# A change to a kernel

A Trainium2 kernel in raw Bass for eight cores. Each change is traced through the code before it is run; then its result is given, and at the end why.

## The reference

~~~python
import math
import numpy as np
import jax
import jax.numpy as jnp
from jax import lax
D_MODEL = 1024
BATCH = 8
SEQ = 2048
DEPTH = 1
CHUNK = 64
HEAD_DIM = 64
D_FF = 2816
EPS = 1e-6
NEG_INF = -1e30
H_A = 8
KV_A = 2
G_A = H_A // KV_A
WINDOW_A = 128
BACK_A = WINDOW_A // CHUNK
H_B = 8
BACK_B = 8
REL_CLIP = 128
N_REL = 2 * REL_CLIP + 1
QA = H_A * HEAD_DIM
KVA = KV_A * HEAD_DIM
QB = H_B * HEAD_DIM
D_IN = QA + 2 * KVA + 3 * QB
SPLITS = (QA, QA + KVA, QA + 2 * KVA, QA + 2 * KVA + QB, QA + 2 * KVA + 2 * QB)
D_MIX = QA + QB
N_MOD = 9
kernel_name = "hybrid_chunk_causal_swa_sink_relbias_macaron"
def rms_norm(x, g):
    x32 = x.astype(jnp.float32)
    y = x32 * lax.rsqrt(jnp.mean(x32 * x32, axis=-1, keepdims=True) + EPS)
    return y.astype(x.dtype) * g
def swiglu(h, w_gate, w_up, w_down):
    return (jax.nn.silu(h @ w_gate) * (h @ w_up)) @ w_down
def chunk_band(t, n_back):
    b, s, h, d = t.shape
    n = s // CHUNK
    tc = t.reshape(b, n, CHUNK, h, d)
    tp = jnp.pad(tc, ((0, 0), (n_back, 0), (0, 0), (0, 0), (0, 0)))
    return jnp.concatenate([tp[:, j:j + n] for j in range(n_back + 1)], axis=2)
def band_distance(n_back):
    i = jnp.arange(CHUNK, dtype=jnp.int32)[:, None]
    j = jnp.arange((n_back + 1) * CHUNK, dtype=jnp.int32)[None, :]
    return n_back * CHUNK + i - j
def band_valid(n_chunks, n_back):
    kc = (jnp.arange(n_chunks, dtype=jnp.int32)[:, None] - n_back
          + jnp.arange((n_back + 1) * CHUNK, dtype=jnp.int32)[None, :] // CHUNK)
    return kc >= 0
def band_attention(q, k_band, v_band, bias, valid, sink):
    scale = q.shape[-1] ** -0.5
    s = jnp.einsum('bnqhgd,bnshd->bnhgqs', q, k_band).astype(jnp.float32) * scale
    s = jnp.where(valid[None, :, None, None, None, :], s + bias[None, None], NEG_INF)
    if sink is None:
        p = jax.nn.softmax(s, axis=-1)
    else:
        sk = sink.astype(jnp.float32)[None, None, :, :, None, None]
        m = jnp.maximum(jnp.max(s, axis=-1, keepdims=True), sk)
        e = jnp.exp(s - m)
        p = e / (jnp.sum(e, axis=-1, keepdims=True) + jnp.exp(sk - m))
    return jnp.einsum('bnhgqs,bnshd->bnqhgd', p.astype(v_band.dtype), v_band)
def alibi_slopes(n_heads):
    return jnp.asarray(np.array([2.0 ** (-8.0 * (i + 1) / n_heads) for i in range(n_heads)], dtype=np.float32))
def hybrid_mixer(h, w_in, b_in, sinks_a, rel_bias_b, g_grp_a, g_grp_b, w_out, b_out):
    b, s, _ = h.shape
    n = s // CHUNK
    proj = h @ w_in + b_in
    qa, ka, va, qb, kb, vb = jnp.split(proj, SPLITS, axis=-1)
    qa = qa.reshape(b, n, CHUNK, KV_A, G_A, HEAD_DIM)
    ka_band = chunk_band(ka.reshape(b, s, KV_A, HEAD_DIM), BACK_A)
    va_band = chunk_band(va.reshape(b, s, KV_A, HEAD_DIM), BACK_A)
    dist_a = jnp.abs(band_distance(BACK_A)).astype(jnp.float32)
    bias_a = (-alibi_slopes(H_A)[:, None, None] * dist_a[None]).reshape(KV_A, G_A, CHUNK, -1)
    oa = band_attention(qa, ka_band, va_band, bias_a, band_valid(n, BACK_A),
                        sinks_a.reshape(KV_A, G_A)).reshape(b, s, QA)
    qb = qb.reshape(b, n, CHUNK, H_B, 1, HEAD_DIM)
    kb_band = chunk_band(kb.reshape(b, s, H_B, HEAD_DIM), BACK_B)
    vb_band = chunk_band(vb.reshape(b, s, H_B, HEAD_DIM), BACK_B)
    rel_idx = jnp.clip(band_distance(BACK_B), -REL_CLIP, REL_CLIP) + REL_CLIP
    bias_b = rel_bias_b.astype(jnp.float32)[:, rel_idx][:, None]
    ob = band_attention(qb, kb_band, vb_band, bias_b, band_valid(n, BACK_B), None).reshape(b, s, QB)
    y = jnp.concatenate([rms_norm(oa, g_grp_a), rms_norm(ob, g_grp_b)], axis=-1)
    return y @ w_out + b_out
def sandwich(x, y_fn, g_pre, g_post, shift, scale, gate, weight):
    h = rms_norm(x, g_pre) * (1.0 + scale[:, None, :]) + shift[:, None, :]
    y = rms_norm(y_fn(h), g_post)
    return x + weight * gate[:, None, :] * y
def setup_inputs(seed: int = 0) -> dict:
    key = jax.random.key(seed)
    ks = jax.random.split(key, 32)
    f32 = jnp.float32
    def w(k, shape, fan_in, mult=1.0):
        return jax.random.normal(k, shape, f32) * (mult * fan_in ** -0.5)
    def gain(k, n):
        return 1.0 + 0.05 * jax.random.normal(k, (DEPTH, n), f32)
    def bias(k, n):
        return 0.02 * jax.random.normal(k, (DEPTH, n), f32)
    return {
        "x": jax.random.normal(ks[0], (BATCH, SEQ, D_MODEL), f32),
        "c": jax.random.normal(ks[1], (BATCH, D_MODEL), f32),
        "w_ada": w(ks[2], (DEPTH, D_MODEL, N_MOD * D_MODEL), D_MODEL, 0.3),
        "b_ada": bias(ks[3], N_MOD * D_MODEL),
        "g_pre_ffn1": gain(ks[4], D_MODEL),
        "w_gate1": w(ks[5], (DEPTH, D_MODEL, D_FF), D_MODEL),
        "w_up1": w(ks[6], (DEPTH, D_MODEL, D_FF), D_MODEL),
        "w_down1": w(ks[7], (DEPTH, D_FF, D_MODEL), D_FF),
        "g_post_ffn1": gain(ks[8], D_MODEL),
        "g_pre_mix": gain(ks[9], D_MODEL),
        "w_in": w(ks[10], (DEPTH, D_MODEL, D_IN), D_MODEL),
        "b_in": bias(ks[11], D_IN),
        "sinks_a": jax.random.normal(ks[12], (DEPTH, H_A), f32),
        "rel_bias_b": 0.5 * jax.random.normal(ks[13], (DEPTH, H_B, N_REL), f32),
        "g_grp_a": gain(ks[14], QA),
        "g_grp_b": gain(ks[15], QB),
        "w_out": w(ks[16], (DEPTH, D_MIX, D_MODEL), D_MIX),
        "b_out": bias(ks[17], D_MODEL),
        "g_post_mix": gain(ks[18], D_MODEL),
        "g_pre_ffn2": gain(ks[19], D_MODEL),
        "w_gate2": w(ks[20], (DEPTH, D_MODEL, D_FF), D_MODEL),
        "w_up2": w(ks[21], (DEPTH, D_MODEL, D_FF), D_MODEL),
        "w_down2": w(ks[22], (DEPTH, D_FF, D_MODEL), D_FF),
        "g_post_ffn2": gain(ks[23], D_MODEL),
    }
def reference(x, c, w_ada, b_ada, g_pre_ffn1, w_gate1, w_up1, w_down1, g_post_ffn1,
              g_pre_mix, w_in, b_in, sinks_a, rel_bias_b, g_grp_a, g_grp_b, w_out, b_out,
              g_post_mix, g_pre_ffn2, w_gate2, w_up2, w_down2, g_post_ffn2):
    bsz = c.shape[0]
    for l in range(DEPTH):
        mod = (jax.nn.silu(c) @ w_ada[l] + b_ada[l]).reshape(bsz, N_MOD, D_MODEL)
        x = sandwich(x, lambda h: swiglu(h, w_gate1[l], w_up1[l], w_down1[l]),
                     g_pre_ffn1[l], g_post_ffn1[l], mod[:, 0], mod[:, 1], mod[:, 2], 0.5)
        x = sandwich(x, lambda h: hybrid_mixer(h, w_in[l], b_in[l], sinks_a[l], rel_bias_b[l],
                                               g_grp_a[l], g_grp_b[l], w_out[l], b_out[l]),
                     g_pre_mix[l], g_post_mix[l], mod[:, 3], mod[:, 4], mod[:, 5], 1.0)
        x = sandwich(x, lambda h: swiglu(h, w_gate2[l], w_up2[l], w_down2[l]),
                     g_pre_ffn2[l], g_post_ffn2[l], mod[:, 6], mod[:, 7], mod[:, 8], 0.5)
    return x
~~~

## The kernel

This version passes the check below. Parts that the changes do not touch are left out, as marked.

~~~python
import numpy as np
from contextlib import ExitStack
import concourse.bass as bass
import concourse.mybir as mybir
from concourse.bass_utils import run_bass_kernel_spmd
F32 = mybir.dt.float32
BF16 = mybir.dt.bfloat16
AF = mybir.ActivationFunctionType
ALU = mybir.AluOpType
D = 1024
SEQ = 2048
DFF = 2816
NJ = DFF // 128
TPH = 8
NSLOT = 3
NFIRST = 7
EPS = 1e-6
NEGM = -30000.0
ENGS = ('pe', 'act', 'dve', 'pool', 'sp')
EST = {'pe': 0.2, 'act': 0.62, 'dve': 0.68, 'pool': 0.6, 'sp': 0.1}
LAT = 0.2
class Sched:
    def __init__(self):
        self.ops = {e: [] for e in ENGS}
        self.cnt = {}
        self.last_w = {}
        self.readers = {}
        self.known = {e: {} for e in ENGS}
        self.reg_prev = {}
        self.reg_cur = {}
        self.restart()
    def restart(self):
        self.t = {e: 0.0 for e in ENGS}
        self.tdma = 0.0
        self.tw = {}
        self.tr = {}
    def avail(self, eng, reads, writes):
        t = 0.0
        for k in list(reads) + list(writes):
            e, f = self.tw.get(k, (eng, 0.0))
            t = max(t, f + (0.0 if e == eng else LAT))
        for k in writes:
            for e, f in self.tr.get(k, {}).items():
                t = max(t, f + (0.0 if e == eng else LAT))
        return t
    def model(self, eng, reads, writes, dma, cost):
        t0 = max(self.t[eng], self.avail(eng, reads, writes))
        if dma is None:
# ... lines 49 to 64 left out
    def phase(self, region):
        prev = self.reg_prev.setdefault(region, {})
        cur = self.reg_cur.setdefault(region, {})
        if cur:
            self.reg_prev[region] = dict(cur)
            self.reg_cur[region] = {}
    def _need(self, eng, ev, needs):
        key, val = ev
        if self.known[eng].get(key, 0) >= val:
            return
        if needs.get(key, 0) < val:
            needs[key] = val
    def op(self, eng, fn, reads=(), writes=(), dma=None, regions=(), cost=None):
        self.model(eng, reads, writes, dma, cost)
        needs = {}
        own = ('E', eng)
        for r in reads:
            ev = self.last_w.get(r)
            if ev is not None:
                if eng == 'pe' and ev[0] == own:
                    continue
                self._need(eng, ev, needs)
        strict = eng != 'pe'
        for w in writes:
            ev = self.last_w.get(w)
            if ev is not None and (strict or ev[0] != own):
                self._need(eng, ev, needs)
            for ev in self.readers.get(w, ()):
                if strict or ev[0] != own:
                    self._need(eng, ev, needs)
        for rg in regions:
            for k, v in self.reg_prev.get(rg, {}).items():
                if k != own:
                    self._need(eng, (k, v), needs)
        for k, v in needs.items():
            self.known[eng][k] = v
        if dma is None:
            key, inc = own, 1
        else:
            key, inc = ('D', dma), 16
        val = self.cnt.get(key, 0) + inc
        self.cnt[key] = val
        ev = (key, val)
        for w in writes:
            self.last_w[w] = ev
            self.readers[w] = []
        for r in reads:
            lst = self.readers.setdefault(r, [])
            lst[:] = [e for e in lst if e[0] != key]
            lst.append(ev)
        for rg in regions:
            cur = self.reg_cur.setdefault(rg, {})
            cur[key] = max(cur.get(key, 0), val)
        self.ops[eng].append((sorted(needs.items(), key=str), fn, key, inc))
        return ev
def _win_perm():
    QA0, KA0, VA0, QB0, KB0, VB0 = 0, 512, 640, 768, 1280, 1792
    idx = []
    for g in range(4):
        for kv in range(2):
            h = kv * 4 + g
            idx += list(range(QA0 + h * 64, QA0 + (h + 1) * 64))
    idx += list(range(QB0, QB0 + 512)) + list(range(KB0, KB0 + 512)) + list(range(VB0, VB0 + 512))
    idx += list(range(KA0, KA0 + 128)) + list(range(VA0, VA0 + 128))
    return np.array(idx, dtype=np.int64)
HORDER = [0, 1, 2, 3, 4, 5, 6, 7]
# ... lines 131 to 151 left out
def build_nc(stage=3, dbg=False):
    nc = bass.Bass("TRN2", target_bir_lowering=False)
    def din(name, shape, dt=F32):
        return nc.dram_tensor(name, list(shape), dt, kind="ExternalInput")
# ... lines 156 to 174 left out
    out_d = nc.dram_tensor("out", [SEQ, D], F32, kind="ExternalOutput").ap()
    ggd = nc.dram_tensor("gg_rows", [3, 8, 128], F32, kind="Internal").ap()
    es = ExitStack()
    def sb(name, shape, dt):
        return es.enter_context(nc.sbuf_tensor(name, list(shape), dt))
    X = sb("X", [128, TPH, D], F32)
    HT = sb("HT", [128, 8, 1024], BF16)
    R1 = sb("R1", [128, 11264], F32)
    R2 = sb("R2", [128, 11264], F32)
    RING = sb("RING", [128, NSLOT, 8, 512], BF16)
    KAP = sb("KAP", [128, 512], BF16)
    KBP = sb("KBP", [128, 4, 512], BF16)
    VAP = sb("VAP", [128, 4, 130], BF16)
    VBP = sb("VBP", [128, 4, 520], BF16)
    GG = sb("GG", [128, 1024], F32)
    EA = sb("EA", [128, 2, 8, 128], BF16)
    EB = sb("EB", [128, 4, 8, 128], BF16)
    QPX = sb("QPX", [128, 1024], BF16)
    XH = sb("XH", [128, 2, 1024], F32)
    SG = sb("SG", [128, 2, 512], F32)
    COLA = sb("COLA", [128, 80], F32)
    COLB = sb("COLB", [128, 69], F32)
    MODT = COLA[:, 0:72]
    GMOD = sb("GMOD", [128, 3, 8], F32)
    IDENT = sb("IDENT", [128, 128], F32)
    IDENTB = sb("IDENTB", [128, 128], BF16)
    YB = sb("YB", [128, 1024], BF16)
    GC = sb("GC", [128, 8], F32)
    SC = sb("SC", [128, 8], BF16)
    NHALF = sb("NHALF", [128, 2], F32)
    EXPS = sb("EXPS", [128, 8], F32)
    EPSC = sb("EPSC", [128, 1], F32)
    SINK = sb("SINK", [128, 8], F32)
    ST = sb("ST", [128, 128], F32)
    BHL = sb("BHL", [128, 1664], BF16)
    ONES = sb("ONES", [128, 128], BF16)
    PSALL = es.enter_context(nc.psum_tensor("psall", [128, 8, 512], F32))
    PS = [PSALL[:, i, :] for i in range(8)]
    PSB = PSALL[:].bitcast(BF16)
    GT = YB[0:8, 0:256].bitcast(F32)
    JNK = SG[:].bitcast(BF16)[:, 0, :]
    VECA = R2[0:80, 2048:2176]
    VECB = R2[0:69, 2304:2432]
    BROW0 = R2[0:1, 0:1664]
    XHB = XH[:].bitcast(BF16)
    R1b = R1[:].bitcast(BF16)
    R2b = R2[:].bitcast(BF16)
    RINGF = RING[:].bitcast(F32).rearrange("p s k c -> p s (k c)")
    SG1B = SG[:].bitcast(BF16)[:, 1, :]
    WOUT = R1b[:, 14336:22528].rearrange("p (i k c) -> p i k c", i=2, c=512)
    ADAB = [(R1b[:, 3072:7168], range(6, 14), 0), (R1b[:, 11264:15360], range(0, 8), 1),
            (R1b[:, 7168:11264], range(14, 22), 0), (R1b[:, 18432:22528], range(14, 22), 1)]
    ADAB = [(a.rearrange("p (k c) -> p k c", c=512), [("AT", j, tb) for j in js]) for a, js, tb in ADAB]
    AT = R1b.rearrange("p (b j t) -> p b j t", b=2, t=512)
    R1R = ("R1lo", "R1hi")
    WD = R2b.rearrange("p (j t) -> p j t", t=1024)
    QAT = R2b[:, 0:4096].rearrange("p (g t) -> p g t", t=1024)
    QBT = R2b[:, 4096:8192].rearrange("p (g t) -> p g t", t=1024)
    KBT = R2b[:, 8192:12288].rearrange("p (g t) -> p g t", t=1024)
    KAT = R2b[:, 12288:13312]
    VA = R2b[:, 13312:14352].rearrange("p (t e) -> p t e", e=130)
    VB = R2b[:, 14352:18512].rearrange("p (t e) -> p t e", e=520)
    NPT = 6
    PT = [R1b[:, 11264 + i * 512:11264 + (i + 1) * 512] for i in range(NPT)]
    QAP = [R2b[:, 18512 + i * 1024:18512 + (i + 1) * 1024].rearrange("p (a g q) -> p a g q", a=2, g=4) for i in range(2)]
    QBP = [v.rearrange("p (h q) -> p h q", q=128) for v in (R2b[:, 20560:21584], QPX[:])]
    S = Sched()
    stcol = [0]
    def newst(n=1):
        c = stcol[0]
        if c + n > 128:
            c = 0
        stcol[0] = c + n
        return c
    ring_items = []
    ring_state = {'issued': 0, 'cycle': 0}
    ring_slot = []
    ring_free = [True] * 8 + [False] * 2
    def ring_pump():
        while ring_state['issued'] < len(ring_items):
            i = ring_state['issued']
            slot = ring_slot[i]
            if not ring_free[slot]:
                return
            ring_free[slot] = False
            dst, src = ring_items[i](slot)
            S.op('pool', (lambda e, dst=dst, src=src: e.dma_start(out=dst, in_=src)),
                 writes=[("ring", slot)] + slot_keys(slot), dma=("ring", slot),
                 regions=("R2",) if NSLOT <= slot < 8 else ())
            ring_state['issued'] = i + 1
            for fn in ring_after.pop(i, ()):
                fn()
    ring_after = {}
    def slot_keys(slot):
        if slot < 8:
            return []
        return ADAB[slot - 6][1]
    def ring_keys(i):
        assert ring_state['issued'] > i, (i, ring_state)
        return [("ring", ring_slot[i])] + slot_keys(ring_slot[i])
    def ring_release(i):
        ring_free[ring_slot[i]] = True
        ring_pump()
    def rbuf(slot):
        if slot < NSLOT:
            return RING[:, slot, :, :]
        if slot >= 8:
            return ADAB[slot - 6][0]
        return R2b[:, (slot - NSLOT) * 4096:(slot - NSLOT + 1) * 4096].rearrange("p (k c) -> p k c", c=512)
    def full(src):
        return lambda slot: (rbuf(slot), src)
    def part256(src):
        return lambda slot: (RING[:, slot, :, 0:256], src)
    def xpair(src):
        return lambda slot: (RINGF[:, slot, :].rearrange("p (a d) -> p a d", a=2), src)
    def plan_half(hf):
        plan = {}
        def add(tag, item, slot=None):
            plan[tag] = len(ring_items)
            ring_items.append(item)
            if slot is None:
                slot = ring_state['cycle']
                ring_state['cycle'] = (slot + 1) % NSLOT
            ring_slot.append(slot)
        def ada(i, hh, slot=None):
            add(("ada", i, hh), full(wada_d[2 * i + hh]), slot)
        for g in range(11):
            if hf == 0 and g in (8, 9):
                for n in ((0, 1, 2, 3) if g == 8 else (4, 5)):
                    ada(2 + n // 2, n % 2, 8 + n % 2)
            add(("gu", 0, g), full(wgu_d[0][g]), g if hf == 0 and 3 <= g < 8 else None)
        if hf == 0:
            for n in range(8):
                ada(5 + n // 2, n % 2)
        for tag, i in ((("win", 4, 0), 4), (("win", 3, 0), 3), (("win", 0), 0), (("win", 1), 1), (("win", 2), 2),
                       (("win", 4, 1), 4), (("win", 3, 1), 3)):
            add(tag, part256(win4_d) if i == 4 else full(win_d[i]))
        for g in range(11):
            add(("gu", 1, g), full(wgu_d[1][g]))
        for g in range(NFIRST):
            add(("gu", 1, g + 11), full(wgu_d[1][g]))
        if hf == 0:
# ... lines 317 to 321 left out
    def ps_key(i):
        return ("ps", i)
    def dma_sp(out, in_, writes, reads=(), ch=None, regions=()):
        S.op('sp', lambda e: e.dma_start(out=out, in_=in_), reads=reads, writes=writes,
             dma=ch, regions=regions)
    def x_load(t, r0, reads=()):
        dma_sp(X[:, t, :], x_d[r0:r0 + 128, :], [("X", t)], reads=reads, ch=("x", t))
    def x_first(ts):
        for t in ts:
            S.op('pool', (lambda e, t=t: e.dma_start(out=X[:, t, :], in_=x_d[t * 128:(t + 1) * 128, :])),
                 writes=[("X", t)], dma=("xf", t))
    def setup_weights():
        x_first(range(4))
        for n, (i, hh) in enumerate(((1, 0), (1, 1), (0, 0), (0, 1))):
            S.op('pool', (lambda e, n=n, i=i, hh=hh: e.dma_start(out=ADAB[n][0], in_=wada_d[2 * i + hh])),
                 writes=[("adab", n)] + ADAB[n][1],
                 dma=("adab", n))
    def setup():
        dma_sp(IDENT[:], ident_d, [("ident",)], ch=("c", 0))
# ... lines 341 to 372 left out
    MASK = QPX[:, 0:512]
    def load_tables():
        for i, (dst, src, key) in enumerate(((MASK, maskB_d, ("qbp", 1)),
                                             (EB[:].rearrange("p a h q -> p (a h q)"), rbT_d, ("eb",)),
                                             (EA[:].rearrange("p a h q -> p (a h q)"), biasA_d, ("ea",)))):
            S.op('pool', (lambda e, dst=dst, src=src: e.dma_start(out=dst, in_=src)), writes=[key], dma=("tab", i))
    def table_op(ty):
        S.op('dve', lambda e: e.scalar_tensor_tensor(
            out=EB[:, ty, :, :], in0=EB[:, ty, :, :], scalar=8.0,
            in1=MASK[:, ty * 128:(ty + 1) * 128].unsqueeze(1).broadcast_to([128, 8, 128]),
            op0=ALU.mult, op1=ALU.add), reads=[("qbp", 1), ("eb",)], writes=[("eb",)])
    def ada_mm(lhs, keys, i, hh):
        bank = 7
        def fn(e):
            ins = None
            for cc in range(4):
                for k in range(8):
                    ins = e.matmul(PS[bank][:, cc:cc + 1], lhsT=lhs[:, k, cc * 128:(cc + 1) * 128],
                                   rhs=SC[:, k:k + 1], start=(k == 0), stop=(k == 7))
            return ins
# ... lines 393 to 397 left out
    def ada_item(i, hh):
        idx = plans[0][("ada", i, hh)]
        ada_mm(rbuf(ring_slot[idx]), ring_keys(idx), i, hh)
        ring_release(idx)
    def make_gmod(s):
        S.op('dve', lambda e: e.scalar_tensor_tensor(out=GMOD[:, s, :], in0=MODT[:, (3 * s + 1) * 8:(3 * s + 1) * 8 + 8],
                                                     scalar=1.0, in1=COLB[:, 8 * s:8 * s + 8],
                                                     op0=ALU.add, op1=ALU.mult),
             reads=[("modt", 3 * s + 1, 0), ("modt", 3 * s + 1, 1), ("colb",)], writes=[("gmod", s)])
    def make_gg(s, wgt):
        gi = 3 * s + 2
        S.op('dve', lambda e: e.scalar_tensor_tensor(out=GC[:], in0=MODT[:, gi * 8:gi * 8 + 8], scalar=wgt,
                                                     in1=COLB[:, 24 + 8 * s:32 + 8 * s], op0=ALU.mult, op1=ALU.mult),
             reads=[("modt", gi, 0), ("modt", gi, 1), ("colb",)], writes=[("gc",)])
        S.op('pe', lambda e: e.transpose(out=PS[7][0:8, 0:128], in_=GC[:], identity=IDENT[:]),
             reads=[("gc",), ("ident",)], writes=[ps_key(7)])
        S.op('dve', lambda e: e.tensor_copy(out=GT, in_=PS[7][0:8, 0:128]), reads=[ps_key(7)], writes=[("yb", 0)])
        dma_sp(ggd[s], GT, [("ggd", s)], reads=[("yb", 0)], ch=("ggd", s))
    def load_gg(s):
        dma_sp(GG[:], ggd[s].rearrange("a b -> (a b)").partition_broadcast(128), [("gg",)],
               reads=[("ggd", s)], ch=("gg",))
    XBUF = [(XHB[:, 0, 0:1024], [("xh", 0)]), (XHB[:, 1, 0:1024], [("xh", 1)]),
            (YB[:], [("yb", 0), ("yb", 1)]), (SG1B, [("sg", 1)])]
    def rstd_act(c, c3):
        c2 = newst(1)
        S.op('act', lambda e: e.activation(out=ST[:, c2:c2 + 1], in_=ST[:, c:c + 1], func=AF.Sqrt, bias=EPSC[:, 0:1], scale=1.0),
             reads=[("st", c), ("epsc",)], writes=[("st", c2)])
        S.op('dve', lambda e: e.reciprocal(out=ST[:, c3:c3 + 1], in_=ST[:, c2:c2 + 1]),
             reads=[("st", c2)], writes=[("st", c3)])
    def rstd(c, c3, n=1):
        k0 = [("st", c + i) for i in range(n)]
        k1 = [("st", c3 + i) for i in range(n)]
        S.op('pool', lambda e: e.tensor_scalar(out=ST[:, c3:c3 + n], in0=ST[:, c:c + n], scalar1=EPS, scalar2=None, op0=ALU.add),
             reads=k0, writes=k1, cost=0.35)
        S.op('pool', lambda e: e.tensor_tensor(out=ST[:, c3:c3 + n], in0=ST[:, c3:c3 + n], in1=NHALF[:, 0:n], op=ALU.pow),
             reads=k1 + [("nhalf",)], writes=k1)
    def front(src, keys, xb, root=None):
        front_scale(src, keys, xb, front_square(src, keys, root or rstd))
    def front_square(src, keys, root=rstd):
        c = newst(1)
        c3 = newst(1)
        S.op('act', lambda e: e.activation(out=JNK[:], in_=src, func=AF.Square, scale=1.0 / 32, accum_out=ST[:, c:c + 1]),
             reads=keys, writes=[("sg", 0), ("st", c)], cost=1.25)
        root(c, c3)
        return c3
    def front_scale(src, keys, xb, c3):
        dst, dkeys = XBUF[xb]
        S.op('dve', lambda e: e.tensor_scalar(out=dst, in0=src, scalar1=ST[:, c3:c3 + 1], scalar2=None, op0=ALU.mult),
             reads=keys + [("st", c3)], writes=dkeys, cost=0.7)
    def mod_evac(s, k, dst, psrc, pkey, wkeys, on_act):
        rd = [pkey, ("gmod", s), ("modt", 3 * s, 0), ("modt", 3 * s, 1)]
        sh = MODT[:, 3 * s * 8 + k:3 * s * 8 + k + 1]
        if on_act:
            S.op('act', lambda e: e.activation(out=dst, in_=psrc, func=AF.Identity, bias=sh, scale=GMOD[:, s, k:k + 1]),
                 reads=rd, writes=wkeys, cost=0.38)
        else:
            S.op('dve', lambda e: e.tensor_scalar(out=dst, in0=psrc, scalar1=GMOD[:, s, k:k + 1], scalar2=sh,
                                                  op0=ALU.mult, op1=ALU.add),
                 reads=rd, writes=wkeys, cost=0.28)
    def back(s, t, xb, bank, split=True):
        src, skeys = XBUF[xb]
        where = lambda k: (bank + 1, (k - 4) * 128) if split and k >= 4 else (bank, k * 128)
        def fn(e):
            ins = None
            for k in range(8):
                bk, c0 = where(k)
                ins = e.transpose(out=PSB[:, bk, c0:c0 + 128], in_=src[:, k * 128:(k + 1) * 128],
                                  identity=IDENTB[:])
            return ins
        S.op('pe', fn, reads=skeys + [("identb",)], writes=[ps_key(bank)] + ([ps_key(bank + 1)] if split else []), cost=0.65)
        for k in range(8):
            bk, c0 = where(k)
            mod_evac(s, k, HT[:, k, t * 128:(t + 1) * 128], PSB[:, bk, c0:c0 + 128], ps_key(bk),
                     [("HT", t, k)], bk != bank)
    def start_block(s):
        for t in range(4):
            src, skeys = XBUF[t]
            front(X[:, t, :], [("X", t)], t, rstd_act)
            def fn(e, t=t, src=src):
                ins = None
                for k in range(8):
                    ins = e.transpose(out=PSB[:, k // 2, (k % 2) * 512 + t * 128:(k % 2) * 512 + (t + 1) * 128],
                                      in_=src[:, k * 128:(k + 1) * 128], identity=IDENTB[:])
                return ins
            S.op('pe', fn, reads=skeys + [("identb",)], writes=[ps_key(b) for b in range(4)])
    def start_block_evac(s):
        for k in range(8):
            mod_evac(s, k, HT[:, k, 0:512], PSB[:, k // 2, (k % 2) * 512:(k % 2) * 512 + 512], ps_key(k // 2),
                     [("HT", t, k) for t in range(4)], (k // 2) % 2 == 1)
    def postnorm_residual(t, b0, b1, final, hf):
        assert b1 == b0 + 1
        c, c3 = post_square(b0, b1)
        post_gate(t, b0, b1, c)
        post_add(t, final, hf, c3)
    def post_square(b0, b1):
        c = newst(1)
        c3 = newst(1)
        S.op('act', lambda e: e.activation(out=JNK.rearrange("p (a b) -> p a b", a=2), in_=PSALL[:, b0:b0 + 2, :],
                                           func=AF.Square, scale=1.0 / 32, accum_out=ST[:, c:c + 1]),
             reads=[ps_key(b0), ps_key(b1)], writes=[("sg", 0), ("st", c)], cost=1.25)
        rstd(c, c3)
        return c, c3
    def post_gate(t, b0, b1, c):
        xb = t % 2
        S.op('dve', lambda e: e.tensor_tensor(
            out=XH[:, xb, :].rearrange("p (a b) -> p a b", a=2), in0=PSALL[:, b0:b0 + 2, :],
            in1=GG[:].rearrange("p (a b) -> p a b", a=2), op=ALU.mult),
            reads=[ps_key(b0), ps_key(b1), ("gg",), ("st", c)], writes=[("xh", xb)], cost=1.25)
    def post_add(t, final, hf, c3):
        xb = t % 2
        S.op('dve', lambda e: e.scalar_tensor_tensor(
            out=X[:, t, :], in0=XH[:, xb, :], scalar=ST[:, c3:c3 + 1], in1=X[:, t, :], op0=ALU.mult, op1=ALU.add),
            reads=[("X", t), ("xh", xb), ("st", c3)], writes=[("X", t)], cost=1.25)
        if final:
            r0 = (hf * TPH + t) * 128
            dma_sp(out_d[r0:r0 + 128, :], X[:, t, :], writes=[], reads=[("X", t)], ch=("o", t))
            if hf == 0:
                x_load(t, (TPH + t) * 128)
    def gu_order(n):
        o = [(g, jj, 0) for g in range(n) for jj in range(2)] + [(g, jj, 1) for g in range(n) for jj in range(2)]
        return o + [(g, jj, tb) for g in range(n, 11) for jj in range(2) for tb in range(2)]
    def wd_piece(f, g):
        S.op('pool', lambda e: e.dma_start(out=WD[:, 2 * g:2 * g + 2, :], in_=wd_d[f][g]),
             writes=[("wd", g)] + ([("ring", NSLOT + g // 2)] if g < 10 else []), dma=("wd", g), regions=("R2",))
    def gu_phase(hf, f, order, hooks, after_g, wd_at):
        plan = plans[hf]
        if f == 0:
            for r in R1R:
                S.phase(r)
            if hf == 1:
                S.phase("R2")
        for q in wd_at.get(-1, ()):
            wd_piece(f, q)
        last = {}
        for i, (g, jj, tb) in enumerate(order):
            last[g] = i
        for i, (g, jj, tb) in enumerate(order):
            for h in hooks.get(i, ()):
                h()
            idx = plan[("gu", f, g)]
            g = g % 11
            rb = rbuf(ring_slot[idx])
            j = g * 2 + jj
            bG = (i % 3) * 2
            bU = bG + 1
            sgi = i % 2
            def fn(e, rb=rb, jj=jj, tb=tb, bG=bG, bU=bU):
                ins = None
                for k in range(8):
                    e.matmul(PS[bG][:], lhsT=rb[:, k, jj * 128:(jj + 1) * 128],
                             rhs=HT[:, k, tb * 512:(tb + 1) * 512], start=(k == 0), stop=(k == 7))
                for k in range(8):
                    ins = e.matmul(PS[bU][:], lhsT=rb[:, k, 256 + jj * 128:256 + (jj + 1) * 128],
                                   rhs=HT[:, k, tb * 512:(tb + 1) * 512], start=(k == 0), stop=(k == 7))
                return ins
            S.op('pe', fn, reads=ring_keys(idx) + [("HT", tb * 4 + tt, k) for tt in range(4) for k in range(8)],
                 writes=[ps_key(bG), ps_key(bU)], regions=("R2",) if NSLOT <= ring_slot[idx] < 8 else ())
            S.op('act', (lambda e, bG=bG, sgi=sgi: e.activation(out=SG[:, sgi, :], in_=PS[bG][:], func=AF.Silu)),
                 reads=[ps_key(bG)], writes=[("sg", sgi)])
            S.op('dve', (lambda e, bU=bU, sgi=sgi, j=j, tb=tb: e.tensor_tensor(
                out=AT[:, tb, j, :], in0=SG[:, sgi, :], in1=PS[bU][:], op=ALU.mult)),
                reads=[("sg", sgi), ps_key(bU)], writes=[("AT", j, tb)], regions=(R1R[tb],))
            g = order[i][0]
            if last[g] == i:
                ring_release(idx)
                for q in wd_at.get(g, ()):
                    wd_piece(f, q)
                for h in after_g.get(g, ()):
                    h()
    def down_phase(hf, final, before_post, after_post):
        for t in range(TPH):
            banks = (0, 1) if t % 2 == 0 else (2, 3)
            for hh in range(2):
                bk = banks[hh]
                if t == 0 and hh == 0:
                    for g in range(11):
                        def fn(e, t=t, hh=hh, bk=bk, g=g):
                            ins = None
                            for j in (2 * g, 2 * g + 1):
                                ins = e.matmul(PS[bk][:], lhsT=AT[:, t // 4, j, (t % 4) * 128:(t % 4 + 1) * 128],
                                               rhs=WD[:, j, hh * 512:(hh + 1) * 512], start=(j == 0), stop=(j == NJ - 1))
                            return ins
                        S.op('pe', fn, reads=[("AT", 2 * g, 0), ("AT", 2 * g + 1, 0), ("wd", g)],
                             writes=[ps_key(bk)], regions=R1R + ("R2",))
                    continue
                def fn(e, t=t, hh=hh, bk=bk):
                    ins = None
                    for j in range(NJ):
                        ins = e.matmul(PS[bk][:], lhsT=AT[:, t // 4, j, (t % 4) * 128:(t % 4 + 1) * 128],
                                       rhs=WD[:, j, hh * 512:(hh + 1) * 512], start=(j == 0), stop=(j == NJ - 1))
                    return ins
                S.op('pe', fn, reads=[("AT", j, t // 4) for j in range(NJ)] + [("wd", g) for g in range(11)],
                     writes=[ps_key(bk)], regions=R1R + ("R2",))
            before_post(t)
            postnorm_residual(t, banks[0], banks[1], final, hf)
            after_post(t)
    def mixer(hf):
# ... lines 595 to 599 left out
        def evac_T(dst, bank, bcol, wkey):
            i = ev_i[0]
            ev_i[0] += 1
            if i % 2 == 0:
                S.op('act', lambda e: e.activation(out=dst, in_=PS[bank][:], func=AF.Identity,
                                                   bias=COLB[:, bcol:bcol + 1], scale=1.0),
                     reads=[ps_key(bank), ("colb",)], writes=[wkey], regions=("R2",))
            else:
                S.op('dve', lambda e: e.tensor_scalar(out=dst, in0=PS[bank][:], scalar1=COLB[:, bcol:bcol + 1],
                                                      scalar2=None, op0=ALU.add),
                     reads=[ps_key(bank), ("colb",)], writes=[wkey], regions=("R2",))
        def proj_T(tag, g, dst3, gi, bcol, name, tb, bank):
            idx = plan[tag]
            slot = ring_slot[idx]
            def fn(e):
                ins = None
                for k in range(8):
                    ins = e.matmul(PS[bank][:], lhsT=RING[:, slot, k, g * 128:(g + 1) * 128],
                                   rhs=HT[:, k, tb * 512:(tb + 1) * 512], start=(k == 0), stop=(k == 7))
                return ins
            S.op('pe', fn, reads=ring_keys(idx) + [("HT", tb * 4 + tt, k) for tt in range(4) for k in range(8)],
                 writes=[ps_key(bank)], cost=1.73)
            dst = dst3[:, gi, tb * 512:(tb + 1) * 512] if gi is not None else dst3[:, tb * 512:(tb + 1) * 512]
            evac_T(dst, bank, bcol, (name, gi, tb))
        def proj_V(tag, t, bank):
            idx = plan[tag]
            slot = ring_slot[idx]
            def fn(e):
                for k in range(8):
                    e.matmul(PS[bank][:], lhsT=HT[:, k, t * 128:(t + 1) * 128], rhs=RING[:, slot, k, 0:512],
                             start=(k == 0), stop=False)
                return e.matmul(PS[bank][:], lhsT=ONES[:, :], rhs=BHL[:, 0:512], start=False, stop=True)
            S.op('pe', fn, reads=ring_keys(idx) + [("HT", t, k) for k in range(8)] + [("ones",), ("bhi",), ("blo",)],
                 writes=[ps_key(bank)], cost=1.95)
            S.op('act', lambda e: e.copy(out=VB[:, t, :].rearrange("p (h e) -> p h e", e=65)[:, :, 0:64],
                                         in_=PS[bank][:].rearrange("p (h d) -> p h d", d=64)),
                 reads=[ps_key(bank)], writes=[("VB", t)], regions=("R2",))
        def proj_VA(tag, t, bank):
            idx = plan[tag]
            slot = ring_slot[idx]
            def fn(e):
                for k in range(8):
                    e.matmul(PS[bank][:, 0:128], lhsT=HT[:, k, t * 128:(t + 1) * 128],
                             rhs=RING[:, slot, k, 128:256], start=(k == 0), stop=False)
                return e.matmul(PS[bank][:, 0:128], lhsT=ONES[:, :], rhs=BHL[:, 512:640], start=False, stop=True)
# ... lines 645 to 683 left out
            def fn(e):
                ins = None
                for k in range(8):
                    ins = e.matmul(PS[bank][:], lhsT=RING[:, slot, k, part * 256 + jj * 128:part * 256 + (jj + 1) * 128],
                                   rhs=HT[:, k, 0:512], start=(k == 0), stop=(k == 7))
                return ins
# ... lines 690 to 703 left out
        def ht_keys(ts):
            return [("HT", t, k) for t in ts for k in range(8)]
# ... lines 706 to 726 left out
        for m in range(TPH):
            M = hf * TPH + m
# ... lines 729 to 733 left out
        NU = len(units)
        SBANKS = (0, 1, 5)
        tyB = {0: 0, -1: 1, -2: 2, -3: 2, -4: 3}
        def kv_src(m, koff):
            mk = m + koff
            if mk >= 0:
                ka = KAT[:, mk * 128:(mk + 1) * 128]
                kb = lambda j: KBT[:, j, mk * 128:(mk + 1) * 128]
                kk = [("KAT", None, mk // 4)], [("KBT", j, mk // 4) for j in range(4)], [("VA", mk), ("vaones",)], [("VB", mk), ("vbones",)]
                return ka, kb, VA[:, mk, :], VB[:, mk, :], kk
            pk = 4 + mk
            ka = KAP[:, pk * 128:(pk + 1) * 128]
            kb = lambda j: KBP[:, j, pk * 128:(pk + 1) * 128]
            return ka, kb, VAP[:, pk, :], VBP[:, pk, :], [[("kvp", i)] for i in range(4)]
        def pads(m):
            qb_ = m % 2
            tl = slice(m * 128, (m + 1) * 128)
            qbv = QBP[qb_].rearrange("p (j r) q -> p j r q", r=2)
            for r in range(2):
                rows = slice(r * 64, r * 64 + 64)
                S.op('dve', (lambda e, r=r, rows=rows: e.tensor_copy(out=QAP[qb_][rows, r, :, :], in_=QAT[rows, :, tl])),
                     reads=[("QAT", g, m // 4) for g in range(4)], writes=[("qap", qb_)], regions=("R2",), cost=0.27)
                S.op('dve', (lambda e, r=r, rows=rows: e.tensor_copy(out=qbv[rows, :, r, :], in_=QBT[rows, :, tl])),
                     reads=[("QBT", g, m // 4) for g in range(4)], writes=[("qbp", qb_)], regions=("R2",), cost=0.27)
        def s_deps(u):
            m, kind, a, ko, x, n = units[u]
            kk = kv_src(m, ko)[4]
            return kk[0 if kind == "A" else 1] + [("qap" if kind == "A" else "qbp", m % 2)], [ps_key(SBANKS[u % 3])]
        def pv_deps(u):
            m, kind, a, ko, x, n = units[u]
            kk = kv_src(m, ko)[4]
            h0 = (8 if kind == "B" else 0) + 4 * a
            return kk[2 if kind == "A" else 3] + [("pt", u % NPT)], [ps_key(2 + i // 7) for i in (h0, h0 + 3)]
# ... lines 767 to 773 left out
                def fn(e):
                    e.matmul(PS[sb_][:], lhsT=IDENTB[:], rhs=EA[:, ko + 1, a * 4:(a + 1) * 4, :].rearrange("p h q -> p (h q)"),
                             start=True, stop=False)
                    return e.matmul(PS[sb_][:], lhsT=ka, rhs=QAP[qb_][:, a, :, :].rearrange("p g q -> p (g q)"),
                                    start=False, stop=True)
                rd = kk[0] + [("qap", qb_), ("ea",), ("identb",)]
            else:
                def fn(e):
                    ins = e.matmul(PS[sb_][:], lhsT=IDENTB[:],
                                   rhs=EB[:, tyB[ko], a * 4:(a + 1) * 4, :].rearrange("p h q -> p (h q)"),
                                   start=True, stop=False)
                    for jj in range(2):
                        j = a * 2 + jj
                        ins = e.matmul(PS[sb_][:, jj * 256:(jj + 1) * 256], lhsT=kb(j),
                                       rhs=QBP[qb_][:, 2 * j:2 * j + 2, :].rearrange("p h q -> p (h q)"),
                                       start=False, stop=(jj == 1))
                    return ins
# ... lines 791 to 797 left out
        def oslot(i, m):
            bank = 2 + i // 7
            first = (m, bank) not in started
            started.add((m, bank))
            return bank, (i % 7) * 65, first
# ... lines 803 to 807 left out
            def fn(e):
                ins = None
                for i in range(4):
                    bk, c, st_ = slots[i]
                    rhs = va[:, a * 65:(a + 1) * 65] if kind == "A" else vb[:, (4 * a + i) * 65:(4 * a + i + 1) * 65]
                    ins = e.matmul(PS[bk][:, c:c + 65], lhsT=PT[pi][:, i * 128:(i + 1) * 128], rhs=rhs, start=st_,
                                   stop=False, skip_group_check=True)
                return ins
# ... lines 816 to 840 left out
        def o_norm(m, v):
            yb = m % 2
            c3 = newst(2)
            for grp in range(2):
                S.op('act', (lambda e, grp=grp: e.activation(out=JNK[:, 0:512], in_=XH[:, yb, grp * 512:(grp + 1) * 512],
                                                             func=AF.Square, scale=512.0 ** -0.5,
                                                             accum_out=ST[:, c3 + grp:c3 + grp + 1])),
                     reads=[("xh", yb)], writes=[("sg", 0), ("st", c3 + grp)], cost=0.85)
            c5 = newst(2)
            rstd(c3, c5, 2)
            v["o"] = c5
        def o_scale(m, v):
            yb = m % 2
            c5 = v["o"]
            for grp in range(2):
                S.op('dve', (lambda e, grp=grp: e.tensor_scalar(out=YB[:, grp * 512:(grp + 1) * 512],
                                                                in0=XH[:, yb, grp * 512:(grp + 1) * 512],
                                                                scalar1=ST[:, c5 + grp:c5 + grp + 1], scalar2=None,
                                                                op0=ALU.mult)),
                     reads=[("xh", yb), ("st", c5 + grp)], writes=[("yb", grp)], cost=0.5)
        def tail_a(m, bank):
            def fn(e):
                ins = None
                for k in range(8):
                    ins = e.transpose(out=PSB[:, bank, k * 128:(k + 1) * 128],
                                      in_=YB[:, k * 128:(k + 1) * 128], identity=IDENTB[:])
                return ins
# ... lines 868 to 873 left out
        def tail_b(m):
            hold[0] = True
            for hh in range(2):
                def fn2(e, hh=hh):
                    for k in range(8):
                        e.matmul(PS[6 + hh][:], lhsT=HT[:, k, m * 128:(m + 1) * 128], rhs=WOUT[:, hh, k, :],
                                 start=(k == 0), stop=False)
                    return e.matmul(PS[6 + hh][:], lhsT=ONES[:, :], rhs=BHL[:, 640 + hh * 512:640 + (hh + 1) * 512],
                                    start=False, stop=True)
                S.op('pe', fn2, reads=[("wo", hh)] + [("HT", m, k) for k in range(8)] + [("ones",), ("bhi",), ("blo",)],
                     writes=[ps_key(6 + hh)], regions=("R1hi",), cost=1.95)
        def back2(m):
            back(2, m, m % 2, 6)
        chains = {}
        hold = [False]
# ... lines 889 to 891 left out
        def first_free(banks):
            return min(banks, key=lambda b: S.avail('pe', [], [ps_key(b)]))
# ... lines 894 to 899 left out
            def sq():
                v["q"], v["p"] = post_square(6, 7)
            def gate():
                post_gate(m, 6, 7, v["q"])
                hold[0] = False
            def fsq():
                v["f"] = front_square(X[:, m, :], fx)
# ... lines 907 to 917 left out
        def can_run(m):
            steps = chains[m]
            if steps[0][0] == 'pe' and hold[0]:
                return False
            return m - 1 not in chains or len(chains[m - 1]) <= len(steps) - 2
        def run_step(m):
            chains[m].pop(0)[2]()
            if not chains[m]:
                del chains[m]
                ready.add(m)
        def step_time(m):
            eng, deps, fn = chains[m][0]
            return S.avail(eng, *deps())
        def run_due():
            for m in sorted(chains):
                while m in chains and can_run(m) and chains[m][0][0] != 'pe':
                    if step_time(m) > max(S.t[chains[m][0][0]], S.t['pe']) + 0.05:
                        break
                    run_step(m)
        def source(u):
            for lst, ok in ((early, True), (mid, True), (gus, 3 in ready)):
                if not ok:
                    return None
                while lst and lst[0][0] is None:
                    lst.pop(0)[2]()
                if lst:
                    return lst
            return None
        def chunk(lst):
            idx, keys, fn = lst.pop(0)
            if lst is gus:
                gpos[1] += 1
            fn(first_free(cbanks))
            while lst and lst[0][0] is None:
                lst.pop(0)[2]()
            if late[0]:
                wdq[0] += 1
                if wdq[0] % 2 == 0 and wdq[0] <= 16:
                    wd_piece(1, wdq[0] // 2 - 1)
        def finish_until(mm):
            while any(m <= mm for m in chains):
                run_step([m for m in sorted(chains) if can_run(m)][0])
        pend = []
        first = {}
        for x, un in enumerate(units):
            first.setdefault(un[0], x)
        pads(0)
        pads4 = False
        ngu = 4 * NFIRST
        gpos = [None, 0]
        saved = False
        u = 0
        while u < NU or pend or chains:
            run_due()
            m = units[u][0] if u < NU else TPH
            if hf == 0 and not saved and not early and not mid:
                saved = True
                save_kv()
            if not pads4 and not early and u >= first[3]:
                pads4 = True
                pads(4)
            if u >= NU and not pend and not late[0]:
                late[0] = True
                S.phase("R2")
                cbanks[:] = [0, 1, 5, 2, 3, 4]
            cand = []
            for c in sorted(chains):
                if can_run(c) and chains[c][0][0] == 'pe':
                    cand.append((step_time(c), 0, lambda c=c: run_step(c)))
            if pend:
                def pv():
                    w = pend.pop(0)
                    if pv_unit(w):
                        mm = units[w][0]
                        finish_until(mm - 2)
                        finalize(mm)
                        chain(mm)
# ... lines 995 to 997 left out
                def su():
                    s_unit(u)
                    pend.append(u)
# ... lines 1001 to 1004 left out
            if lst and (late[0] or not hold[0]) and ring_state['issued'] > lst[0][0]:
                t = S.avail('pe', ring_keys(lst[0][0]) + lst[0][1], [ps_key(first_free(cbanks))])
                prio = 3
                if lst is gus and u < NU:
                    if gpos[1] < ngu * (u - gpos[0]) / (NU - gpos[0]):
                        prio = 1.5
                    elif gpos[1] >= ngu:
                        t += 0.8
                cand.append((t, prio, lambda: chunk(lst)))
# ... lines 1014 to 1029 left out
        load_gg(2)
        o = [(g, jj, 1) for g in range(NFIRST, NFIRST + 3) for jj in range(2)]
        o += [(10, jj, tb) for jj in range(2) for tb in range(2)]
        return o + [(g + 11, jj, 1) for g in range(NFIRST) for jj in range(2)]
    def save_kv():
        for i, (dst, src, keys) in enumerate((
                (KAP[:], KAT[:, 512:1024], [("KAT", None, 1)]),
                (KBP[:], KBT[:, :, 512:1024], [("KBT", j, 1) for j in range(4)]),
                (VAP[:], VA[:, 4:8, :], [("VA", t) for t in range(4, 8)] + [("vaones",)]),
                (VBP[:], VB[:, 4:8, :], [("VB", t) for t in range(4, 8)] + [("vbones",)]))):
            dma_sp(dst, src, [("kvp", i)], reads=keys, ch=("kv", i), regions=("R2",))
    wd_late = {7: [8], 8: [9], 9: [10]}
    def first_tiles():
        for t in range(4, 7):
            front(X[:, t, :], [("X", t)], t - 4, rstd_act)
    def hooks_first():
        def h1():
            back(0, 4, 0, 6)
            front(X[:, 7, :], [("X", 7)], 0, rstd_act)
        def gates():
            make_gg(0, 0.5)
            load_gg(0)
        a = {1: [h1], 2: [lambda: back(0, 5, 1, 6)], 3: [lambda: back(0, 6, 2, 6)], 4: [lambda: back(0, 7, 0, 6)]}
        for n, i in enumerate((12, 13, 17, 18, 22, 23)):
            a[i] = [lambda n=n: ada_item(2 + n // 2, n % 2)]
        a[11] = [lambda: wd_piece(0, 10)]
        a[14] = [gates]
        a[24] = [lambda: make_gmod(1)]
        return a
    def down_mix(hf):
        def before(t):
            if hf != 0:
                return
            ada_item(5 + t // 2, t % 2)
            if t == 1:
                make_gg(1, 1.0)
            if t == 5:
                make_gmod(2)
            if t == 7:
                make_gg(2, 0.5)
            if 3 <= t < 7:
                table_op(t - 3)
        def after(t):
            if t < TPH - 1:
                front(X[:, t, :], [("X", t)], t % 2)
            if t >= 1:
                back(1, t - 1, (t - 1) % 2, 4)
        down_phase(hf, False, before, after)
    def down_final(hf):
        def after(t):
            if hf != 0:
                return
            idx = plans[0][("xp", t // 2)]
            src = RINGF[:, ring_slot[idx], (t % 2) * 1024:(t % 2) * 1024 + 1024]
            front(src, ring_keys(idx), 2 + t % 2)
            if t % 2 == 1:
                ring_release(idx)
            if t >= 1:
                back(0, t - 1, 2 + (t - 1) % 2, 4)
        down_phase(hf, True, lambda t: None, after)
    wd_plain = {-1: [0]}
    for q in range(10):
        wd_plain[q] = [q + 1]
    setup_weights()
    setup()
    S.phase("R2")
    ring_after[plans[0][("gu", 0, 1)]] = [lambda: x_first(range(4, TPH))]
    ring_pump()
    start_block(0)
    for n, (i, hh) in enumerate(((1, 0), (1, 1), (0, 0), (0, 1))):
        ada_mm(ADAB[n][0], [("adab", n)] + ADAB[n][1], i, hh)
        if n == 1:
            make_gmod(0)
    ring_free[8] = ring_free[9] = True
    ring_pump()
    start_block_evac(0)
    first_tiles()
    for hf in range(2):
        if hf == 0:
            gu_phase(0, 0, gu_order(7), hooks_first(), {10: [load_tables]},
                     {5: [0], 6: [1, 2, 3], 7: [4, 5, 6, 7], 8: [8, 9]})
        else:
            gu_phase(1, 0, gu_order(2), {1: [lambda: back(0, 7, 3, 6)]}, {}, wd_plain)
        down_mix(hf)
        rest = mixer(hf)
        gu_phase(hf, 1, rest, {}, {}, wd_late)
        down_final(hf)
        if hf == 0:
            load_gg(0)
    sem_keys = sorted(S.cnt.keys(), key=str)
    sems = {}
    for i, k in enumerate(sem_keys):
        sems[k] = es.enter_context(nc.semaphore(f"s{i}"))
    def run_engine(e, name):
        for needs, fn, key, inc in S.ops[name]:
            for k, v in needs:
                e.wait_ge(sems[k], v)
            ins = fn(e)
            ins.then_inc(sems[key], inc)
        if name == 'sp':
            for k in sem_keys:
                e.wait_ge(sems[k], S.cnt[k])
    with nc.Block() as block:
        @block.tensor
        def _(e):
            run_engine(e, 'pe')
        @block.scalar
        def _(e):
            run_engine(e, 'act')
        @block.vector
        def _(e):
            run_engine(e, 'dve')
        @block.gpsimd
        def _(e):
            run_engine(e, 'pool')
        @block.sync
        def _(e):
            run_engine(e, 'sp')
    es.close()
    return nc
_NC_CACHE = {}
# ... lines 1151 to 1161 left out
        idx = np.clip(q_ - s_ - koff * 128, -128, 128) + 128
        for slot, h in enumerate(HORDER):
# ... lines 1164 to 1169 left out
    def cols(w, n):
        return np.ascontiguousarray(w.reshape(8, 128, w.shape[1] // n, n).transpose(2, 1, 0, 3))
    def gu(a, b):
        return np.ascontiguousarray(np.concatenate([cols(f(inp[a])[0], 256), cols(f(inp[b])[0], 256)], axis=3))
    def down(a):
        return np.ascontiguousarray(f(inp[a])[0].reshape(11, 2, 128, 1024).transpose(0, 2, 1, 3))
# ... lines 1176 to 1195 left out
def kernel(stage=3, **inputs):
    in_maps = _prep_inputs(inputs)
    if stage not in _NC_CACHE:
        _NC_CACHE[stage] = build_nc(stage)
    nc = _NC_CACHE[stage]
    res = run_bass_kernel_spmd(nc, in_maps, core_ids=list(range(8)))
    out = np.stack([np.asarray(r["out"], dtype=np.float32) for r in res.results], axis=0)
    return out
~~~

## The check

Each version is built for the chip and then run in the instruction-level simulator with its race detector on. The run must end, and the outputs must be finite and agree with the reference within bounds. A version can fail by a data race, a semaphore race, a deadlock, NaN or inf, wrong values, a read of memory that it has not written, or a refusal by the build. The simulator fills memory that was never written with NaN and refuses most reads of bytes that still belong to an earlier tile.

## Change 1, to the kernel above

~~~diff
--- before.py
+++ after.py
@@ -259,19 +259,19 @@
             ring_free[slot] = False
             dst, src = ring_items[i](slot)
             S.op('pool', (lambda e, dst=dst, src=src: e.dma_start(out=dst, in_=src)),
-                 writes=[("ring", slot)] + slot_keys(slot), dma=("ring", slot),
+                 writes=slot_keys(slot), dma=("ring", slot),
                  regions=("R2",) if NSLOT <= slot < 8 else ())
             ring_state['issued'] = i + 1
             for fn in ring_after.pop(i, ()):
                 fn()
     ring_after = {}
     def slot_keys(slot):
-        if slot < 8:
-            return []
-        return ADAB[slot - 6][1]
+        if NSLOT <= slot < 8:
+            return [("ring", slot, i) for i in range(2)]
+        return [("ring", slot)] + (ADAB[slot - 6][1] if slot >= 8 else [])
     def ring_keys(i):
         assert ring_state['issued'] > i, (i, ring_state)
-        return [("ring", ring_slot[i])] + slot_keys(ring_slot[i])
+        return slot_keys(ring_slot[i])
     def ring_release(i):
         ring_free[ring_slot[i]] = True
         ring_pump()
@@ -518,7 +518,7 @@
         return o + [(g, jj, tb) for g in range(n, 11) for jj in range(2) for tb in range(2)]
     def wd_piece(f, g):
         S.op('pool', lambda e: e.dma_start(out=WD[:, 2 * g:2 * g + 2, :], in_=wd_d[f][g]),
-             writes=[("wd", g)] + ([("ring", NSLOT + g // 2)] if g < 10 else []), dma=("wd", g), regions=("R2",))
+             writes=[("wd", g)] + ([("ring", NSLOT + g // 2, g % 2)] if g < 10 else []), dma=("wd", g), regions=("R2",))
     def gu_phase(hf, f, order, hooks, after_g, wd_at):
         plan = plans[hf]
         if f == 0:
@@ -963,7 +963,7 @@
             first.setdefault(un[0], x)
         pads(0)
         pads4 = False
-        ngu = 4 * NFIRST
+        ngu = 3 * NFIRST
         gpos = [None, 0]
         saved = False
         u = 0
@@ -1109,7 +1109,7 @@
             gu_phase(0, 0, gu_order(7), hooks_first(), {10: [load_tables]},
                      {5: [0], 6: [1, 2, 3], 7: [4, 5, 6, 7], 8: [8, 9]})
         else:
-            gu_phase(1, 0, gu_order(2), {1: [lambda: back(0, 7, 3, 6)]}, {}, wd_plain)
+            gu_phase(1, 0, gu_order(2), {3: [lambda: back(0, 7, 3, 6)]}, {}, wd_plain)
         down_mix(hf)
         rest = mixer(hf)
         gu_phase(hf, 1, rest, {}, {}, wd_late)
~~~

### Trace

1. Hunks in order.
 - `ring_pump`: the write list becomes `slot_keys(slot)`. This touches keys only; the DMA, its semaphore `("ring", slot)` and its region stay.
 - `slot_keys` / `ring_keys`: slots 3..7 (the R2 buffers) get two keys `("ring", slot, 0/1)`. Other slots get `("ring", slot)`, plus the AT keys for slots 8 and 9.
 - `wd_piece`: piece g < 10 now writes the key `("ring", 3 + g//2, g%2)`.
 - `ngu`: 28 becomes 21, which affects emission order in the mixer.
 - Second half's first `gu_phase`: the hook `back(0, 7, 3, 6)` moves from index 1 to index 3. It touches XBUF[3], PSUM banks 6 and 7, and HT tile 7.

2. Do the key lists for unsplit slots keep their content? Before, slot 1 gave `[("ring", 1)]` for both load and read; now `slot_keys(1)` gives the same. Slot 8 before gave `("ring", 8)` plus `ADAB[2][1]`. Now the `slot >= 8` arm gives `[("ring", slot)] + ADAB[slot - 6][1]`, which is the same list. Nothing moved there.

3. Does each half key name the right bytes? `rbuf(slot)` for slot 3 is R2b 0..4095, for slot 5 it is 8192..12287, and for slot 7 it is 16384..20479. `WD[:, 2*g:2*g+2, :]` covers 2048g..2048g+2047. Piece 0 is 0..2047 (slot 3, half 0), piece 5 is 10240..12287 (slot 5, half 1), and piece 9 is 18432..20479 (slot 7, half 1). The mapping is exact. Piece 10 covers 20480..22527, beyond every slot, and takes no ring key as before.

4. Does a piece still wait for the matmuls reading the old contents? The PE op reads `ring_keys(idx)`, so both halves of the slot list that PE event as reader and the ring DMA as last writer. In the first half, `gu_order(7)` finishes g = 3 at its second tb before `wd_at[5]` emits piece 0. Pieces 1..3 come after g = 6 (slots 3 and 4), pieces 4..7 after g = 7 (slots 5 and 6), and pieces 8 and 9 after g = 8 (slot 7, holding g = 7). Every reader is emitted before the piece that overwrites it, so `for ev in self.readers.get(w, ())` yields the wait.

5. What wait was dropped? Formerly odd piece 2s+1 found piece 2s as the last writer and waited for that DMA. The two write disjoint bytes and use separate semaphores `("wd", g)`, and the down matmuls read `("wd", g)` for each g. An odd piece now takes the PE readers directly from its own half, so no hazard depended on the dropped wait. Reuse of one `("wd", g)` semaphore is still ordered by the readers of that key.

6. Can `ngu = 21` break an order? It enters only `prio = 1.5` and `t += 0.8`, that is, which candidate is emitted next. A chunk still needs `ring_state['issued'] > lst[0][0]`, and its hazards come from keys. Fewer paced chunks leave more for the `late` stage, where `wdq[0]` issues pieces 0..7 after `S.phase("R2")`. More late chunks can only help that count reach 16. The lines that drain leftovers and build `gu_chunk` are left out, so the drain itself cannot be settled. The printed lines show no fault.

7. The moved hook. In the second half the order is `gu_order(2)`: index 0 = (0,0,0), 1 = (0,1,0), 2 = (1,0,0), 3 = (1,1,0), 4 = (0,0,1). HT tile 7 is first needed at index 4, where tb = 1 reads tiles 4..7. A hook at index 3 is emitted before that, so the consumer side is in order. Banks 6 and 7 are outside the gu banks, since `bG = (i % 3) * 2` gives 0..5.

8. Now the source side: who wrote XBUF[3], and does it last until index 3? `XBUF` entry 3 is `(SG1B, [("sg", 1)])`, and `SG1B = SG[:].bitcast(BF16)[:, 1, :]`, the whole of `SG[:, 1, :]` (512 fp32 = 1024 bf16). `down_final(0)` at t = 7 runs `front(src, ring_keys(idx), 2 + t % 2)` with buffer 3, leaving normalised tile 7 in SG1B. In that same call `back(0, t - 1, ...)` handles only tile 6 from YB. Tile 7 therefore waits for the hook.

9. Between them, the gu loop uses `sgi = i % 2`, and the ACT op does `e.activation(out=SG[:, sgi, :], in_=PS[bG][:], func=AF.Silu)`.
 - i = 0: sgi = 0, SG1B untouched.
 - i = 1: hooks run first. The old hook read SG1B here, before the Silu write, and the write-after-read key held the Silu back. With the new table nothing runs, and Silu writes all of `SG[:, 1, :]` with key `("sg", 1)`.
 - i = 2: sgi = 0.
 - i = 3: the hook now runs `back`, whose transposes read `("sg", 1)`. The last writer of that key is ACT's Silu of index 1.
 The normalised tile 7 is gone by then, on every schedule, because emission order fixes which write comes first.

10. Is it a race? The PE op reads key `("sg", 1)` and waits on ACT's event. The DVE read of `SG[:, 1, :]` at index 1 is only another read. The Silu of index 3 waits on the PE reader. All accesses are ordered; the data is simply not the tile.

11. What does the transpose see? SG holds fp32 Silu results, and `src[:, k * 128:(k + 1) * 128]` reads them as bf16. Each fp32 word yields two bf16 values. The upper half is a truncated Silu value, while the lower half is the fp32's low mantissa bits. Bits 14..7 of that half serve as the bf16 exponent. For ordinary fp32 results these bits are close to uniform, so about 1 in 256 is all ones, meaning inf or NaN. There are 128 × 512 = 65536 low halves, so about 256 such values are expected, besides finite ones near 1e38.

12. Where do they go? `back` places them in banks 6 and 7, and `mod_evac` computes value × GMOD + shift into HT tile 7, keeping NaN. From index 4 on, matmuls with tb = 1 contract over all 8 k of HT, so the affected token columns become NaN. Silu and the product carry them into AT, then through `down_phase` into X tile 7 of the second half and to `out_d`. A NaN in a transpose against the identity can spread further, because 0 × NaN is NaN.

13. Weighing. The key split closes by exact byte mapping and full reader lists. The pacing change shows no fault in print. The hook move is certain: SG1B is overwritten at index 1 and read at index 3. It is ordered, so no race report is due from it. The damage reads fp32 bits as bf16, making non-finite values near certain before any comparison of finite values. The forecast is NaN or inf, with merely wrong values as the weaker alternative.

Verdict before the run: it produces NaN or inf (chance of passing: 2 in 100).

### Result

The version produced NaN or inf.

~~~text
NonfiniteError: psall has 36 nan elements, 0.2197265625%
~~~

## Trying a fix

Steps 8 to 11 found this fault: the hook at index 3 transposes `SG1B` after the Silu of index 1 overwrote it. The NaN elements that the message counts in `psall` fit those transposes, which write fp32 bits read as bf16 into banks 6 and 7.

~~~diff
--- before.py
+++ after.py
@@ -1110,5 +1110,5 @@
                      {5: [0], 6: [1, 2, 3], 7: [4, 5, 6, 7], 8: [8, 9]})
         else:
-            gu_phase(1, 0, gu_order(2), {3: [lambda: back(0, 7, 3, 6)]}, {}, wd_plain)
+            gu_phase(1, 0, gu_order(2), {1: [lambda: back(0, 7, 3, 6)]}, {}, wd_plain)
         down_mix(hf)
         rest = mixer(hf)
~~~

At index 1 the hook is emitted before the Silu that writes `("sg", 1)`, so the transposes read the normalised tile 7 and the Silu waits for them. The patch adds no new access. The split keys match their bytes and keep the PE readers. What remains open is `ngu = 21`: it changes the mixer's emission order, part of which is left out, and the NaN could have hidden a fault there. A pass is likely. Chance of passing: 88 in 100.

The patched version passed the check.

The pass confirms that the hook's place was the fault; the patched version was not run on a chip. The patch cures it: the transposes again come before the Silu that overwrites `("sg", 1)`. It gives up the hook move, one part of the change, and index 1 is the latest hook place ahead of that write. The key split and `ngu = 21` passed together, so neither is proven alone.

## Why change 1 failed

The rule comes from the code: `SG1B` is all of `SG[:, 1, :]`, and the gu loop writes that slot whenever `sgi = i % 2` is 1, so whatever is parked there has to be read first. A chip would be harmed by the later hook too (not run): the semaphore waits force the overwrite before the read.

The trace in hindsight. Steps 8 and 9 decided it, and they hold. Step 11's 65536 / 256 = 256 recounts correctly over the whole tile; per transposed block of 128 × 128 it is 32, against 36 reported, which the message's percentage puts out of 16384, one such block. The result bears on step 12's doubt about NaN spreading through the identity: one spread NaN would fill a line of 128, and only 36 appeared, so the simulator did not spread it. The run stopped at PSUM, so step 12's path through HT to `out_d` was not run. Step 6 left the drain and `gu_chunk` open for want of lines; the patched version, which leaves the key split and `ngu = 21` untouched, passed.

To carry over. When a hook that consumes a parked buffer moves to a later loop index, check which trips write those bytes, from the old index itself up to but not including the new one: the key tracker orders the overwrite, so no race is reported.
